# A change to a kernel

A Trainium2 kernel in raw Bass for eight cores. Each change is traced through the code before it is run; then its result is given, and at the end why.

## The inputs

From the reference program:

~~~python
D_MODEL = 1024
BATCH = 8
SEQ = 2048
DEPTH = 1
DEC_BATCH = 128
DEC_SEQ = 1
PAST_LEN = 16384
D_MIX = 2 * D_MODEL
SSD_WIDTH = (3 * D_MIX) // 4
SSD_HEAD_DIM = 64
SSD_HEADS = SSD_WIDTH // SSD_HEAD_DIM
SSD_GROUPS = 4
SSD_HEADS_PER_GROUP = SSD_HEADS // SSD_GROUPS
SSD_STATE = 64
SSD_CONV_W = 4
SSD_CHUNK = 128
CONV_DIM = SSD_WIDTH + 2 * SSD_GROUPS * SSD_STATE
POOL_WIDTH = D_MIX - SSD_WIDTH
POOL_WINDOWS = (2, 4, 8, 16)
POOL_GROUPS = len(POOL_WINDOWS)
POOL_GROUP_DIM = POOL_WIDTH // POOL_GROUPS
POOL_MAX = max(POOL_WINDOWS)
D_FF = 128 * ((8 * D_MODEL // 3 + 127) // 128)
FFN_CONV_W = 3
IN_COLS = SSD_WIDTH + CONV_DIM + SSD_HEADS + POOL_WIDTH
EPS = 1e-6
def setup_inputs(seed: int = 0) -> dict:
    key = jax.random.key(seed)
    ks = jax.random.split(key, 24)
    f32 = jnp.float32
    L = DEPTH
    def nrm(k, shape, scale):
        return jax.random.normal(k, shape, f32) * scale
    dt0 = jnp.exp(jax.random.uniform(ks[10], (L, SSD_HEADS), f32, math.log(1e-3), math.log(1e-1)))
    return {
        "x_prompt": nrm(ks[0], (BATCH, SEQ, D_MODEL), 1.0),
        "x_sample": nrm(ks[1], (DEC_BATCH, DEC_SEQ, D_MODEL), 1.0),
        "state_ssm": nrm(ks[2], (L, DEC_BATCH, SSD_HEADS, SSD_HEAD_DIM, SSD_STATE), 0.1),
        "state_conv": nrm(ks[3], (L, DEC_BATCH, SSD_CONV_W - 1, CONV_DIM), 1.0),
        "state_pool": nrm(ks[4], (L, DEC_BATCH, POOL_MAX - 1, POOL_WIDTH), 1.0),
        "state_ffn_conv": nrm(ks[5], (L, DEC_BATCH, FFN_CONV_W - 1, 2 * D_FF), 1.0),
        "norm1_w": 1.0 + nrm(ks[6], (L, D_MODEL), 0.02),
        "w_in": nrm(ks[7], (L, D_MODEL, IN_COLS), D_MODEL ** -0.5),
        "conv_w": nrm(ks[8], (L, SSD_CONV_W, CONV_DIM), SSD_CONV_W ** -0.5),
        "conv_b": nrm(ks[9], (L, CONV_DIM), 0.02),
        "dt_bias": dt0 + jnp.log(-jnp.expm1(-dt0)),
        "a_log": jnp.log(jax.random.uniform(ks[11], (L, SSD_HEADS), f32, 1.0, 16.0)),
        "d_skip": 1.0 + nrm(ks[12], (L, SSD_HEADS), 0.1),
        "ssd_norm_w": 1.0 + nrm(ks[13], (L, SSD_WIDTH), 0.02),
        "pool_w": nrm(ks[14], (L, POOL_GROUPS, POOL_GROUP_DIM, POOL_GROUP_DIM), POOL_GROUP_DIM ** -0.5),
        "pool_scale": 1.0 + nrm(ks[15], (L, POOL_WIDTH), 0.1),
        "w_out": nrm(ks[16], (L, D_MIX, D_MODEL), D_MIX ** -0.5),
        "norm2_w": 1.0 + nrm(ks[17], (L, D_MODEL), 0.02),
        "w_up": nrm(ks[18], (L, D_MODEL, 2 * D_FF), D_MODEL ** -0.5),
        "ffn_conv_w": nrm(ks[19], (L, FFN_CONV_W, 2 * D_FF), FFN_CONV_W ** -0.5),
        "ffn_conv_b": nrm(ks[20], (L, 2 * D_FF), 0.02),
        "w_down": nrm(ks[21], (L, D_FF, D_MODEL), D_FF ** -0.5),
        "final_norm_w": 1.0 + nrm(ks[22], (D_MODEL,), 0.02),
    }
~~~

## The kernel

This version passes the check below. Parts that the changes do not touch are left out, as marked.

~~~python
import contextlib
import numpy as np
import concourse.bass as bass
import concourse.mybir as mybir
from concourse.bass_utils import run_bass_kernel_spmd
F32 = mybir.dt.float32
BF16 = mybir.dt.bfloat16
AF = mybir.ActivationFunctionType
ALU = mybir.AluOpType
AX = mybir.AxisListType
NCORES = 8
D = 1024
SEQ = 2048
# ... lines 14 to 18 left out
SSDW = 1536
CONVD = 2048
POOLW = 512
DFF = 2816
INC = 4120
EPS = 1e-6
T1 = 256
T2 = 512
# ... lines 27 to 35 left out
    def did(self, *event):
        self.count += self.step
        self.table[event] = self.count
        return self.sem, self.step
    def after(self, *event):
        return self.sem, self.table.get(event, 1)
    def total(self):
        return self.sem, max(self.table.values(), default=1)
def bc(ap, shape):
    return ap.to_broadcast(list(shape))
def build_pass(table):
# ... lines 47 to 49 left out
    EI, EO = "ExternalInput", "ExternalOutput"
    x_p = dram("x_p", [SEQ, D], EI)
# ... lines 52 to 77 left out
    conv_p = dram("conv_p", [3, CONVD], EO)
    conv_s = dram("conv_s", [NS, 3, CONVD], EO)
    pool_p = dram("pool_p", [15, POOLW], EO)
# ... lines 81 to 83 left out
    x2s = dram("x2s", [SEQ + NS, D], "Internal")
# ... lines 85 to 89 left out
    st = contextlib.ExitStack()
    def signal(name, step=1):
        return Signal(nc, st, name, table, step)
    def sb(stack, name, shape, dt=F32):
        return stack.enter_context(nc.sbuf_tensor(name, list(shape), dt))
    ps = st.enter_context(nc.psum_tensor("ps", [128, 8, 512], F32))
    ident = sb(st, "ident", [128, 128])
# ... lines 97 to 108 left out
    n1w = vecA[:, 0:8]
    n2w = vecA[:, 8:16]
    ssdw = vecA[:, 96:108]
    pscale = vecA[:, 108:112]
    def cw(k, c):
        return vecA[:, 16 + k * 16 + c:17 + k * 16 + c]
# ... lines 115 to 145 left out
    proj_free = signal("proj_free")
    dt_mm = signal("dt_mm")
    cb_mmed = signal("cb_mmed")
    cb_act = signal("cb_act")
    chan_tr = signal("chan_tr")
    chan_act = signal("chan_act")
    chan_dve = signal("chan_dve")
    conv_act = signal("conv_act")
    conv_dve = signal("conv_dve")
    conv_pool = signal("conv_pool")
# ... lines 156 to 158 left out
    ssd_dve = signal("ssd_dve")
    ssd_pool = signal("ssd_pool")
    y_tr = signal("y_tr")
    y_act = signal("y_act")
    y_dve = signal("y_dve")
# ... lines 164 to 174 left out
    xin_ld = signal("xin_ld", 16)
    xres_ld = signal("xres_ld", 16)
    x2_st = signal("x2_st", 16)
# ... lines 178 to 184 left out
    f_norm_act = signal("f_norm_act")
    f_hn_tr = signal("f_hn_tr")
    f_hn_dve = signal("f_hn_dve")
# ... lines 188 to 204 left out
    tail_pe = signal("tail_pe")
    tail_act = signal("tail_act")
    tail_st = signal("tail_st", 16)
    ws = st.enter_context(contextlib.ExitStack())
    WA = sb(st, "WA", [128, 8 * INC + 16 * D], BF16)
# ... lines 210 to 216 left out
    up_at = 0
# ... lines 218 to 222 left out
    def w_up_of(kc, cc):
        b = up_block[cc]
        i = cc - UPB[b][0]
        return up_view[b][:, kc, i * 128:(i + 1) * 128]
# ... lines 227 to 232 stand in the diff
    junk = sb(ws, "junk", [128, D], BF16)
# ... lines 234 to 491 left out
            e.tensor_tensor(Tb[:, 0, :], B_r[:], C_r[:], ALU.mult).then_inc(*smp_dve.did("bc"))
# ... lines 493 to 514 left out
            e.tensor_tensor(y_tok[:], y_tok[:], zs[:], ALU.mult).then_inc(*smp_dve.did("gated"))
# ... lines 516 to 610 left out
# ... lines 611 to 617 stand in the diff
    halo = sb(pst, "halo", [128, 16, 3])
    x_tok = [sb(pst, f"x_tok{i}", [128, 2, SSDW], BF16) for i in range(2)]
    BT16 = sb(pst, "BT16", [128, 2, T1], BF16)
    Cz = [sb(pst, f"Cz{i}", [128, 4, T1], BF16) for i in range(2)]
    Bz = [sb(pst, f"Bz{i}", [128, 2, 4, 128], BF16) for i in range(2)]
    V = sb(pst, "V", [128, 4, 15 + T1])
# ... lines 624 to 637 left out
    zy = [sb(pst, f"zy{i}", [128, SSDW]) for i in range(2)]
# ... lines 639 to 642 left out
    H32 = sb(pst, "H32", [128, 768])
    H16 = sb(pst, "H16", [128, 768], BF16)
# ... lines 645 to 650 stand in the diff
    WIN = []
    for g in range(4):
        cur, lo = V[:, g, :], 0
        for s in range(g + 1):
# ... lines 655 to 657 left out
            SUMS.append((g, step, lo, cur, nxt))
            cur = nxt
# ... lines 660 to 676 stand in the diff
    def proj_bank(what, c, i):
        return 4 + PROJ.index((what, c, i)) % 2
    def await_bank(e, what, c, i):
        n = PROJ.index((what, c, i)) - 2
# ... lines 681 to 687 stand in the diff
        if event in sig.table:
            e.wait_ge(*sig.after(*event))
    with nc.Block() as block:
        def group_mm(e, c, i):
# ... lines 692 to 694 left out
            gi, vi = channels(c, i)
# ... lines 696 to 775 left out
        def state_mm(e, c, jj):
            if not is_chunk(c):
                return
# ... lines 779 to 784 stand in the diff
                g = 2 * jj + a
                m = e.matmul(ps[:, 6 + jj, 0:384], Bz[t % 2][:, j, g, :], xw[:, g * 384:(g + 1) * 384],
                             start=a == 0, stop=a == 1)
            m.then_inc(*ssd_mm.did(c, "state", jj))
# ... lines 789 to 805 left out
        def out_proj(e, c, lo, hi):
            if not is_chunk(c):
                return
            for i in range(lo, hi):
                hh, kc = i // 16, i % 16
                if i == 0:
# ... lines 812 to 827 stand in the diff
            wait(e, hn_dve, c - 1, half)
            wait(e, y_dve, c - 5, "ycat", 1 + half)
# ... lines 830 to 833 left out
        def chan_transpose(e, c, q):
# ... lines 835 to 847 stand in the diff
                    src = xc[(3 * t + q) % 2][:, i, :] if q < 3 else BT16[:, i, :]
                    m = e.transpose(psb[:, j * 512 + i * 128:j * 512 + (i + 1) * 128], src[:, j * 128:(j + 1) * 128], identb[:])
# ... lines 850 to 867 left out
        def pool_proj(e, c, half):
            if not is_chunk(c) or c % 2 == 0:
                return
            t = c // 2
            await_bank(e, "p", c, half)
            wait(e, win_dve, *((t,) if half else (t, 1, "m")))
            for g in (2 * half, 2 * half + 1):
                m = e.matmul(ps[:, proj_bank("p", c, half), (g % 2) * T1:(g % 2 + 1) * T1], pw16[:, g, :], mT16[:, g, :])
            m.then_inc(*pool_mm.did(t, half))
        def cb_mm(e, c):
            if not is_chunk(c):
                return
            t, j = c // 2, c % 2
            wait(e, chan_act, t, 15, 1)
            wait(e, chan_act, t, 13)
            wait(e, dt_dve, t + 1, "bias") if j else wait(e, dt_dve, t, "acum")
            wait(e, ssd_dve, c - 1, "state", 1)
            for g in range(4):
# ... lines 886 to 900 stand in the diff
                out_proj(e, c - 2, 5, 9)
                group_mm(e, c, 0)
# ... lines 903 to 920 left out
# ... lines 921 to 962 stand in the diff
# ... lines 963 to 966 left out
        def end_scales(e, c):
# ... lines 968 to 972 left out
            for a in range(2):
                src = sm[t % 2][a * 64:(a + 1) * 64, 2, :].rearrange("p (j jj x) -> p j jj x", j=2, jj=2)
                dst = cdecH[t % 2][a * 64:(a + 1) * 64, :, :].rearrange("p j (jj r) -> p j jj r", jj=2)
# ... lines 976 to 989 left out
        def group_tap(e, c, i):
# ... lines 991 to 993 left out
            gi, vi = channels(c, i)
            bank = proj_bank("g", c, i)
            wait(e, proj_mm, "g", c, i)
            if vi is not None:
                wait(e, win_pool, t, "shift", vi)
# ... lines 999 to 1017 stand in the diff
                wait(e, cb_mmed, 2 * t - 3)
                wait(e, init_pool, "Cz")
# ... lines 1020 to 1024 left out
            if q == 3:
                wait(e, cb_mmed, 2 * t - 1)
                wait(e, chan_tr, t - 1, 3)
                dst = BT16[:, gi - 12, :]
            else:
                m = 3 * t + q - 2
                wait(e, chan_tr, m // 3, m % 3)
                dst = xc[(3 * t + q) % 2][:, gi % 4, :]
            e.activation(dst, Acc[n % 6][:], AF.Silu, bias=cb(gi)).then_inc(*chan_act.did(t, gi))
        def chan_tok(e, c, q):
            t = next_tile(c)
            if t is None or q in (None, 3):
                return
            wait(e, chan_tr, t, q)
# ... lines 1039 to 1048 stand in the diff
            wait(e, y_act, c - 5, "sq", 1)
            wait(e, y_act, c - 6, "yn")
            wait(e, y_dve, c - 6, "yn")
# ... lines 1052 to 1058 stand in the diff
            wait(e, y_act, c - 1, "sq", 1)
            wait(e, y_dve, c - 1, "sq", 3)
            wait(e, norm_act, c + 4, "sq")
            e.activation(s, s, AF.Ln, bias=eps_t[:], scale=1.0).then_inc(*norm_act.did(c, "ln"))
# ... lines 1063 to 1069 stand in the diff
        def y_scale(e, c, g):
# ... lines 1071 to 1099 left out
        def y_square(e, c, g):
            if not is_chunk(c):
                return
            wait(e, y_dve, c, "gated", g)
            wait(e, norm_act, c + 4, "sq") if g == 0 else wait(e, y_act, c, "sq", 0)
            e.activation(junk[:, 0:384], zy[c % 2][:, g * 384:(g + 1) * 384], AF.Square, scale=384 ** -0.5,
                         accum_out=ss[(c + 1) % 2][:, g:g + 1]).then_inc(*y_act.did(c, "sq", g))
        def pool_scale_out(e, c, half):
            if not is_chunk(c) or c % 2 == 0:
                return
            t = c // 2
            wait(e, pool_mm, t, half)
            wait(e, out_mm, c - 2, 1)
            for g in (2 * half, 2 * half + 1):
                m = e.activation(ycatP[:, g, :], ps[:, proj_bank("p", c, half), (g % 2) * T1:(g % 2 + 1) * T1], AF.Copy,
                                 scale=pscale[:, g:g + 1])
            m.then_inc(*proj_free.did("p", c, half))
        def cb_copy(e, c):
            if not is_chunk(c):
                return
# ... lines 1120 to 1136 stand in the diff
                group_tap(e, c, 1)
                decay_exp(e, c, 4)
# ... lines 1139 to 1146 stand in the diff
                hn_scale(e, c + 4)
                gate_silu(e, c, 1)
                group_tap(e, c, 4)
# ... lines 1150 to 1183 stand in the diff
            t = c // 2
            wait(e, ssd_act, t, "sm")
            wait(e, ssd_pool, c - 3, "xw")
            e.tensor_tensor(w2[t % 2][:], sm[t % 2][:, 1, :], dt_tok[t % 2][:], ALU.mult).then_inc(*ssd_dve.did(t, "w2"))
# ... lines 1188 to 1212 left out
        def conv(e, c, pair):
# ... lines 1214 to 1217 left out
            for k in range(3):
                for i in pair:
                    n = n0 + i
                    if k:
                        e.wait_ge(*conv_dve.after(n, k - 1))
# ... lines 1223 to 1229 stand in the diff
                return
            blk = zy[c % 2][:, b * 512:(b + 1) * 512]
            wait(e, ssd_mm, c, "ydiag", 2 * b + 1)
            wait(e, proj_free, "z", c - 1, b)
            e.tensor_tensor(blk, ps[:, y_bank(c, b), :], blk, ALU.mult).then_inc(*y_dve.did(c, "gated", b))
        def y_square2(e, c, g):
            if not is_chunk(c):
                return
            wait(e, y_dve, c, "gated", 2)
            wait(e, y_dve, c - 1, "sq", 3) if g == 2 else wait(e, y_dve, c, "sq", 2)
            yg = zy[c % 2][:, g * 384:(g + 1) * 384]
            e.scalar_tensor_tensor(junkB[:], yg, 1.0 / 384, yg, ALU.mult, ALU.mult,
                                   accum_out=ss[(c + 1) % 2][:, g:g + 1]).then_inc(*y_dve.did(c, "sq", g))
# ... lines 1243 to 1250 left out
        def y_evict(e, c, b):
            if not is_chunk(c):
                return
            wait(e, y_tr, c, b)
            wait(e, out_mm, c - 1, 1)
            e.tensor_tensor(ycatS[:, b * 4:b * 4 + 4, :], ps[:, 2 + b % 2, :].rearrange("p (k t) -> p k t", k=4),
                            bc(ssdw[:, b * 4:b * 4 + 4].unsqueeze(2), [128, 4, 128]),
                            ALU.mult).then_inc(*y_dve.did(c, "ycat", b))
# ... lines 1259 to 1265 left out
        def residual(e, c, hh):
            if not is_chunk(c):
                return
            e.wait_ge(*xres_ld.after(c))
            wait(e, out_mm, c, hh)
# ... lines 1271 to 1277 stand in the diff
            wait(e, proj_mm, "g", c - 5, 9)
# ... lines 1279 to 1285 stand in the diff
            if t is None or c % 2 == 0:
                return
            wait(e, chan_tr, t, 3)
            wait(e, ssd_mm, 2 * t - 3, "state", 1)
            wait(e, init_pool, "Bz")
            src = ps[:, 6, :].bitcast(BF16).rearrange("p (j x) -> p j x", j=2)
            for q in range(4):
                i, a = q // 2, q % 2
                m = e.tensor_copy(Bz[t % 2][:, :, q, a * 64:(a + 1) * 64], src[:, :, i * 128 + a * 64:i * 128 + (a + 1) * 64])
                m.then_inc(*chan_dve.did(t, "Bz") if q == 3 else chan_dve.did(t, "Bz", q))
# ... lines 1296 to 1349 left out
        def _(e):
            for h in range(H):
                e.tensor_scalar(Dmat[:, h, :], ident[:], D_bc[:, h:h + 1], None, ALU.mult).then_inc(*init_dve.did(h))
# ... lines 1353 to 1364 stand in the diff
                gated(e, c, 1)
                mix(e, c, 4)
                mix(e, c, 5)
                conv(e, c, (0, 1))
# ... lines 1369 to 1393 stand in the diff
            if not 0 <= n < 16 * NT1:
                return
            wait(e, conv_dve, n - 4, 2)
# ... lines 1397 to 1407 stand in the diff
            t, j = c // 2, c % 2
            wait(e, ssd_dve, t, "w2")
            wait(e, chan_act, t, "tok", 2)
            wait(e, ssd_mm, c - 1, "state", 1)
            e.tensor_tensor(xw[:].rearrange("p (h d) -> p h d", h=H), x_tok[t % 2][:, j, :].rearrange("p (h d) -> p h d", h=H),
                            heads(w2[t % 2][:, j * H:(j + 1) * H], H), ALU.mult).then_inc(*ssd_pool.did(c, "xw"))
        def decay_state(e, c):
            if not is_chunk(c):
                return
            t, j = c // 2, c % 2
            wait(e, ssd_act, t, "cdecH")
            wait(e, ssd_dve, c - 1, "state", 1)
            wait(e, ssd_act, c - 1, "H16")
            wait(e, init_pool, "H32")
            Hv = H32[:].rearrange("p (h d) -> p h d", d=P)
            e.tensor_tensor(Hv, Hv, heads(cdecH[t % 2][:, j, :], 12), ALU.mult).then_inc(*ssd_pool.did(c, "decay"))
# ... lines 1424 to 1446 left out
        def _(e):
# ... lines 1448 to 1457 left out
            for c in SLOTS:
                t = next_tile(c)
                if not is_chunk(c) and t is None:
                    continue
# ... lines 1462 to 1474 stand in the diff
                        window_shift(e, c, 0)
                        window_shift(e, c, 2)
                    elif i == 7:
                        window_shift(e, c, 1)
                        window_shift(e, c, 3)
            wait(e, proj_mm, "z", NCH - 2, 2)
            wait(e, proj_mm, "g", NCH - 3, 9)
# ... lines 1482 to 1516 stand in the diff
    ws.close()
    fst = contextlib.ExitStack()
    w_dn_sb = sb(fst, "w_dn_sb", [128, 22, D], BF16)
# ... lines 1520 to 1535 stand in the diff
# ... lines 1536 to 1542 left out
    SJ = 4
# ... lines 1544 to 1553 left out
    with nc.Block() as block:
        def load_rows(e, t, j):
# ... lines 1556 to 1562 stand in the diff
        def load_residual(e, t, j):
            n = 128 if j < SJ else NS
# ... lines 1565 to 1570 left out
            r0 = t * T2 + j * 128
            e.dma_start(out=xr[0:n, j % 2, :], in_=x2s[r0:r0 + n, :]).then_inc(*xr_ld[j % 2].did(t, j))
        def store_rows(e, t, j):
            n = 128 if j < SJ else NS
            r0 = t * T2 + j * 128
# ... lines 1576 to 1610 left out
        def tap(e, t, fc, half, k):
            cc = 22 * half + fc
            if k == 0:
                e.wait_ge(*up_act.after(t, fc, half, "tap"))
                e.wait_ge(*up_pool.after(t, fc, half, "load"))
            else:
                e.wait_ge(*up_dve.after(t, fc, half, 0))
# ... lines 1618 to 1624 stand in the diff
                                ps[:, 2 * (j % 2) + half, 0:4 * n].rearrange("p (k t) -> p k t", k=4),
                                bc(n2w[:, half * 4:half * 4 + 4].unsqueeze(2), [128, 4, n]),
                                ALU.mult).then_inc(*f_hn_dve.did(t, j, half))
# ... lines 1628 to 1640 left out
        def hn_transpose2(e, t, j, n):
            e.wait_ge(*f_norm_act.after(t, j, "xn"))
            for half in range(2):
                b = 2 * (j % 2) + half
                if j >= 2:
                    e.wait_ge(*f_hn_dve.after(t, j - 2, half))
                elif t:
                    e.wait_ge(*up_act.after(t - 1, 20 + half, j, "tap"))
                for q in range(4):
                    kc = half * 4 + q
                    tr = e.transpose(ps[:, b, q * n:(q + 1) * n], xb[0:n, j % 2, kc * 128:(kc + 1) * 128], ident[0:n, 0:n])
                tr.then_inc(*f_hn_tr.did(t, j, half))
        def down(e, t, j):
            n = 128 if j < SJ else NS
            for hh in range(2):
# ... lines 1656 to 1664 left out
                for fc in range(22):
                    if j == 0 and hh == 0 and fc >= 16:
                        e.wait_ge(*up_dve.after(t, fc, "act"))
                    m = e.matmul(ps[0:n, b, :], actT[:, fc, j * 128:j * 128 + n] if j < SJ else actS[:, fc, :],
                                 w_dn_sb[:, fc, hh * 512:(hh + 1) * 512], start=fc == 0, stop=fc == 21)
# ... lines 1670 to 1677 stand in the diff
                    load_rows(e, t + 1, 0)
                    load_rows(e, t + 1, 1)
# ... lines 1680 to 1707 left out
        def _(e):
# ... lines 1709 to 1714 left out
            for t in range(NT2):
                for fc in range(22):
                    for half in range(2):
                        cc = 22 * half + fc
                        if fc >= 2:
                            e.wait_ge(*up_dve.after(t, fc - 2, half, 1))
                            e.wait_ge(*up_pool.after(t, fc - 2, half, "save"))
                        elif t:
# ... lines 1723 to 1730 stand in the diff
                        e.wait_ge(*up_act.after(t, fc, half, "raw"))
                        e.wait_ge(*up_pool.after(t, fc, half, "load"))
# ... lines 1733 to 1740 stand in the diff
                        cc = 22 * half + fc
# ... lines 1742 to 1770 left out
            for b in range(2):
                e.wait_ge(*row_tr.after("s", b))
                w = 512 if b == 0 else 256
                e.activation(rows_s[:, 4 * b:4 * b + w // 128, :].rearrange("p i c -> p (i c)"), ps[:, b, 0:w],
                             AF.Copy).then_inc(*row_act.did("s", b))
            e.wait_ge(*row_tr.after("p"))
            e.activation(rows_p[0:88, :], ps[0:88, 2, 0:128], AF.Copy).then_inc(*row_act.did("p"))
            e.dma_start(out=ffn_s[:, 0, :], in_=st_ffn[:, 1, :]).then_inc(*ffn_old_st.did())
            for j in range(1, 5):
# ... lines 1780 to 1787 stand in the diff
# ... lines 1788 to 1830 left out
# ... lines 1831 to 1838 stand in the diff
                    for q in range(11):
                        if q % 4 == 0:
                            e.wait_ge(*dn_dve.after(t - 1, 2 if q == 8 else 3, "add", q // 4 % 2))
# ... lines 1842 to 1848 stand in the diff
                        if t == 0:
                            e.wait_ge(*w_up_in[up_block[cc]].after())
# ... lines 1851 to 1857 stand in the diff
                        if fc == 0:
                            e.wait_ge(*stf_dve.total())
                        for half in range(2):
                            cc = 22 * half + fc
# ... lines 1862 to 1948 left out
~~~

## The check

Each version is built for the chip and then run in the instruction-level simulator with its race detector on. The run must end, and the outputs must be finite and agree with the reference within bounds. A version can fail by a data race, a semaphore race, a deadlock, NaN or inf, wrong values, a read of memory that it has not written, or a refusal by the build. The simulator fills memory that was never written with NaN and refuses most reads of bytes that still belong to an earlier tile.

## Change 1, to the kernel above

~~~diff
--- before.py
+++ after.py
@@ -227,6 +227,7 @@
     def load_up(e, b):
         lo, hi = UPB[b]
         e.dma_start(out=up_view[b], in_=w_up_v[:, :, lo * 128:hi * 128]).then_inc(*w_up_in[b].did())
+    hnA = sb(st, "hnA", [128, 2, 8, T1], BF16)
     w_in_sb = WA[:, 0:8 * INC].rearrange("p (k c) -> p k c", k=8)
     w_out_sb = WA[:, 8 * INC:8 * INC + 16 * D].rearrange("p (k c) -> p k c", k=16)
     pw16 = sb(ws, "pw16", [128, 4, 128], BF16)
@@ -611,7 +612,7 @@
     sst.close()
     pst = contextlib.ExitStack()
     xin = sb(pst, "xin", [128, D])
-    hnT = [sb(pst, f"hnT{i}", [128, 8, T1], BF16) for i in range(2)]
+    hnT = [hnA[:, i] for i in range(2)]
     Rst = [sb(pst, f"Rst{i}", [128, 3 + T1]) for i in range(4)]
     Acc = [sb(pst, f"Acc{i}", [128, T1]) for i in range(6)]
     xc = [sb(pst, f"xc{i}", [128, 4, T1], BF16) for i in range(2)]
@@ -645,6 +646,9 @@
     ycatS = sb(pst, "ycatS", [128, 12, 128], BF16)
     ycatP = sb(pst, "ycatP", [128, 4, T1], BF16)
     xres = sb(pst, "xres", [128, D])
+    tail_conv = [x_tok[0][:].rearrange("p j c -> p (j c)").bitcast(F32)[:, q * 512:(q + 1) * 512] for q in range(3)]
+    tail_conv.append(Cz[0][:].rearrange("p g t -> p (g t)").bitcast(F32))
+    tail_pool = Bz[0][:].rearrange("p j g n -> p (j g n)").bitcast(F32)
     L = 15 + T1
     NCH = SEQ // 128
     SUMS = []
@@ -660,17 +664,20 @@
         WIN.append(cur)
     LASTSUM = [0, 2, 5, 9]
     SLOTS = range(-4, NCH + 1)
+    CONV_ORDER = (14, 15, 0, 1, 2, 3, 4, 5, 12, 13, 6, 7, 8, 9, 10, 11)
     def heads(v, n):
         return bc(v.unsqueeze(2), [128, n, P])
     def is_chunk(c):
         return 0 <= c < NCH
+    def is_normed(c):
+        return 0 <= c < NCH + 4
     def next_tile(c):
         t = c // 2 + 1
         return t if 0 <= t < NT1 else None
     PROJ = []
     for c in SLOTS:
         for what, i in (("g", 0), ("g", 1), ("z", 0), ("g", 2), ("p", 0), ("g", 3), ("z", 1), ("g", 4), ("g", 5), ("z", 2),
-                        ("g", 6), ("p", 1), ("g", 7), ("g", 8), ("g", 9)):
+                        ("g", 6), ("g", 7), ("p", 1), ("g", 8), ("g", 9)):
             if (what == "g" and next_tile(c) is not None) or (what == "z" and is_chunk(c + 1)) or \
                     (what == "p" and is_chunk(c) and c % 2):
                 PROJ.append((what, c, i))
@@ -681,7 +688,7 @@
         if n >= 0:
             wait(e, proj_free, *PROJ[n])
     def channels(c, i):
-        return (8 * (c % 2) + i, None) if i < 8 else (None, 2 * (c % 2) + i - 8)
+        return (CONV_ORDER[8 * (c % 2) + i], None) if i < 8 else (None, 2 * (c % 2) + i - 8)
     def y_bank(c, b):
         return (3 * c + b) % 2
     def wait(e, sig, *event):
@@ -779,6 +786,7 @@
             t, j = c // 2, c % 2
             wait(e, res_dve, c - 2, jj)
             wait(e, cb_act, c)
+            wait(e, chan_act, t, "tok", 2)
             wait(e, chan_dve, t, "Bz")
             wait(e, ssd_pool, c, "xw")
             for a in range(2):
@@ -812,16 +820,16 @@
                     wait(e, y_dve, c, "ycat", 2)
                     wait(e, proj_free, "p", c | 1, 1)
                     wait(e, ssd_dve, c + 1, "state", 0)
-                    wait(e, chan_act, (c + 1) // 2 + 1, "tok", 0)
-                    wait(e, chan_dve, (c + 1) // 2 + 1, "Bz") if c % 2 == 0 else None
+                    wait(e, chan_act, (c + 1) // 2 + 1, "tok", (c + 1) % 2)
                 elif i == 16:
                     wait(e, cb_act, c + 2)
+                    wait(e, chan_act, (c + 2) // 2, "tok", 2)
                 lhs = ycatS[:, kc, :] if kc < 12 else ycatP[:, kc - 12, c % 2 * 128:(c % 2 + 1) * 128]
                 m = e.matmul(ps[:, 6 + hh, :], lhs, w_out_sb[:, kc, hh * 512:(hh + 1) * 512], start=kc == 0, stop=kc == 15)
                 if kc == 15:
                     m.then_inc(*out_mm.did(c, hh))
         def hn_transpose(e, c, half):
-            if not is_chunk(c):
+            if not is_normed(c):
                 return
             if half == 0:
                 wait(e, norm_act, c, "xn")
@@ -835,13 +843,15 @@
             t = next_tile(c)
             if t is None or q is None:
                 return
-            psb = ps[:, 6, :].bitcast(BF16)
-            if q < 2:
+            psb = ps[:, 7 if q == 2 else 6, :].bitcast(BF16)
+            if q == 2:
+                wait(e, cb_act, c + 1)
+            elif q == 1:
+                wait(e, chan_dve, t, "Bz")
+            else:
                 wait(e, ssd_dve, c, "state", 0)
-                wait(e, chan_dve, t - 1, "Bz")
-                wait(e, chan_act, t, "tok", q - 1)
-            else:
-                wait(e, chan_act, t, "tok", q - 1)
+                wait(e, chan_act, t - 1, "tok", 1)
+                wait(e, chan_act, t, "tok", 0)
             for i in range(4 if q < 3 else 2):
                 wait(e, chan_act, t, 4 * q + i)
                 for j in range(2):
@@ -886,15 +896,26 @@
                 m = e.matmul(ps[:, 7, g * 128:(g + 1) * 128], BT16[:, g // 2, j * 128:(j + 1) * 128],
                              Cz[t % 2][:, g, j * 128:(j + 1) * 128])
             m.then_inc(*cb_mmed.did(c))
+        def tail_transposes(e):
+            e.wait_ge(*conv_pool.total())
+            e.wait_ge(*proj_free.total())
+            for q in range(5):
+                wait(e, tail_act, "conv", q - 2)
+                for i in range(4):
+                    if q < 4:
+                        m = e.transpose(ps[0:3, 4 + q % 2, i * 128:(i + 1) * 128], halo[:, q * 4 + i, :], ident[:])
+                    else:
+                        m = e.transpose(ps[0:15, 4, i * 128:(i + 1) * 128], V[:, i, T1:T1 + 15], ident[:])
+                m.then_inc(*tail_pe.did(*(("conv", q) if q < 4 else ("pool",))))
         @block.tensor
         def _(e):
             for c in SLOTS:
                 decay_mm(e, c, 0)
                 decay_mm(e, c, 1)
-                cb_mm(e, c)
                 yoff_mm(e, c, 0)
                 yoff_mm(e, c, 1)
                 out_proj(e, c - 2, 0, 5)
+                chan_transpose(e, c - 1, 2 if c % 2 == 0 else None)
                 decay_mm(e, c, 2)
                 yadd_mm(e, c, 0)
                 ydiag_mm(e, c, 0)
@@ -921,42 +942,34 @@
                 y_transpose(e, c - 1, 0)
                 group_mm(e, c, 2)
                 y_transpose(e, c - 1, 1)
+                pool_proj(e, c, 0)
+                group_mm(e, c, 3)
                 state_mm(e, c, 0)
                 state_mm(e, c, 1)
-                pool_proj(e, c, 0)
-                group_mm(e, c, 3)
                 gate_mm(e, c, 1)
                 y_transpose(e, c - 1, 2)
                 group_mm(e, c, 4)
                 hn_transpose(e, c + 4, 0)
                 group_mm(e, c, 5)
-                chan_transpose(e, c, c % 2)
+                chan_transpose(e, c, 3 if c % 2 else None)
                 gate_mm(e, c, 2)
                 hn_transpose(e, c + 4, 1)
                 group_mm(e, c, 6)
-                pool_proj(e, c, 1)
-                chan_transpose(e, c, 2 if c % 2 else None)
                 group_mm(e, c, 7)
                 small_mm(e, c)
+                pool_proj(e, c, 1)
                 group_mm(e, c, 8)
-                chan_transpose(e, c, 3 if c % 2 else None)
+                cb_mm(e, c + 1)
+                chan_transpose(e, c, c % 2)
                 group_mm(e, c, 9)
+                if c == NCH:
+                    tail_transposes(e)
+            for q in range(6):
+                wait(e, ssd_dve, NCH - 1, "state", 1)
+                wait(e, tail_act, "pool")
+                wait(e, tail_act, "state", q - 2)
+                e.transpose(ps[:, 4 + q % 2, 0:128], H32[:, q * 128:(q + 1) * 128], ident[:]).then_inc(*tail_pe.did("state", q))
             out_proj(e, NCH - 1, 0, 32)
-            for q in range(4):
-                e.wait_ge(*(proj_free.total() if q < 2 else tail_act.after("conv", q - 2)))
-                e.wait_ge(*conv_pool.total())
-                for i in range(4):
-                    m = e.transpose(ps[0:3, 4 + q % 2, i * 128:(i + 1) * 128], halo[:, q * 4 + i, :], ident[:])
-                m.then_inc(*tail_pe.did("conv", q))
-            e.wait_ge(*tail_act.after("conv", 2))
-            e.wait_ge(*proj_free.total())
-            for i in range(4):
-                m = e.transpose(ps[0:15, 4, i * 128:(i + 1) * 128], V[:, i, T1:T1 + 15], ident[:])
-            m.then_inc(*tail_pe.did("pool"))
-            for q in range(6):
-                e.wait_ge(*(ssd_dve.after(NCH - 1, "state", 1) if q < 2 else tail_act.after("state", q - 2)))
-                e.wait_ge(*y_dve.after(NCH - 1, "gated", 2))
-                e.transpose(ps[:, q % 2, 0:128], H32[:, q * 128:(q + 1) * 128], ident[:]).then_inc(*tail_pe.did("state", q))
         def exp_sums(e, c):
             if c % 2 or not is_chunk(c):
                 return
@@ -999,19 +1012,19 @@
                 wait(e, init_pool, "V")
                 e.activation(V[:, vi, 15:15 + T1], ps[:, bank, 0:T1], AF.Copy).then_inc(*proj_free.did("g", c, i))
                 return
-            n = 16 * t + gi
+            n = 16 * t + 8 * (c % 2) + i
             wait(e, conv_dve, n - 4, 2)
             wait(e, conv_pool, n - 4, "save")
             e.activation(Rst[n % 4][:, 3:3 + T1], ps[:, bank, 0:T1], AF.Copy).then_inc(*conv_act.did(n, "raw"))
-            m = n - 6
-            wait(e, chan_act, m // 16, m % 16, *((1,) if m % 16 >= 14 else ()))
+            old = CONV_ORDER[(n - 6) % 16]
+            wait(e, chan_act, (n - 6) // 16, old, *((1,) if old >= 14 else ()))
             e.activation(Acc[n % 6][:], ps[:, bank, 0:T1], AF.Copy, scale=cw(3, gi)).then_inc(*proj_free.did("g", c, i))
         def group_silu(e, c, i):
             t = next_tile(c)
-            gi = 8 * (c % 2) + i
             if t is None:
                 return
-            n, q = 16 * t + gi, gi // 4
+            n, gi = 16 * t + 8 * (c % 2) + i, CONV_ORDER[8 * (c % 2) + i]
+            q = gi // 4
             wait(e, conv_dve, n, 2)
             if gi >= 14:
                 wait(e, ssd_mm, 2 * t - 3, "yoff", 2)
@@ -1039,10 +1052,10 @@
             wait(e, ssd_mm, 2 * t - 3, "ydiag", 5)
             wait(e, ssd_pool, 2 * t - 3, "xw")
             e.activation(x_tok[t % 2][:, :, q * 512:(q + 1) * 512],
-                         ps[:, 6, :].bitcast(BF16).rearrange("p (j x) -> p j x", j=2),
+                         ps[:, 7 if q == 2 else 6, :].bitcast(BF16).rearrange("p (j x) -> p j x", j=2),
                          AF.Copy).then_inc(*chan_act.did(t, "tok", q))
         def hn_square(e, c):
-            if not is_chunk(c):
+            if not is_normed(c):
                 return
             e.wait_ge(*xin_ld.after(c))
             wait(e, norm_act, c - 1, "sq")
@@ -1052,7 +1065,7 @@
             wait(e, norm_act, c - 2, "xn")
             e.activation(junk[:], xin[:], AF.Square, scale=D ** -0.5, accum_out=ss[c % 2][:, 4:5]).then_inc(*norm_act.did(c, "sq"))
         def rstd(e, c):
-            cols = slice(0 if is_chunk(c - 1) else 4, 5 if is_chunk(c + 4) else 4)
+            cols = slice(0 if is_chunk(c - 1) else 4, 5 if is_normed(c + 4) else 4)
             if cols.start == cols.stop:
                 return
             s = ss[c % 2][:, cols]
@@ -1063,7 +1076,7 @@
             e.wait_ge(*norm_act.after(c, "ln"))
             e.activation(s, s, AF.Exp, scale=-0.5).then_inc(*norm_act.did(c, "rstd"))
         def hn_scale(e, c):
-            if not is_chunk(c):
+            if not is_normed(c):
                 return
             wait(e, norm_act, c - 4, "rstd")
             e.activation(xin[:], xin[:], AF.Copy, scale=ss[c % 2][:, 4:5]).then_inc(*norm_act.did(c, "xn"))
@@ -1120,17 +1133,27 @@
             wait(e, cb_mmed, c)
             wait(e, ssd_dve, c - 1, "M", 5)
             e.activation(CBsb[:].rearrange("p g l -> p (g l)"), ps[:, 7, :], AF.Copy).then_inc(*cb_act.did(c))
+        def tail_rows(e):
+            for q in range(4):
+                e.wait_ge(*tail_pe.after("conv", q))
+                e.activation(tail_conv[q][0:3, :], ps[0:3, 4 + q % 2, :], AF.Copy).then_inc(*tail_act.did("conv", q))
+            e.wait_ge(*tail_pe.after("pool"))
+            e.activation(tail_pool[0:15, :], ps[0:15, 4, :], AF.Copy).then_inc(*tail_act.did("pool"))
         @block.scalar
         def _(e):
             for c in SLOTS:
                 exp_sums(e, c)
                 decay_exp(e, c, 0)
-                cb_copy(e, c)
+                group_tap(e, c - 1, 8)
                 decay_exp(e, c, 1)
+                group_tap(e, c - 1, 9)
+                chan_tok(e, c - 1, 2 if c % 2 == 0 else None)
                 end_scales(e, c)
-                hn_square(e, c + 4)
+                y_square(e, c - 1, 0)
+                y_square(e, c - 1, 1)
                 decay_exp(e, c, 2)
                 group_tap(e, c, 0)
+                hn_square(e, c + 4)
                 rstd(e, c)
                 decay_exp(e, c, 3)
                 y_scale(e, c - 1, 1)
@@ -1139,8 +1162,12 @@
                 decay_exp(e, c, 5)
                 softplus(e, c)
                 gate_silu(e, c, 0)
+                if c % 2:
+                    group_silu(e, c - 1, 6)
+                if c % 2:
+                    group_silu(e, c - 1, 7)
+                group_tap(e, c, 2)
                 group_silu(e, c, 0)
-                group_tap(e, c, 2)
                 group_silu(e, c, 1)
                 pool_scale_out(e, c, 0)
                 group_tap(e, c, 3)
@@ -1150,34 +1177,25 @@
                 group_silu(e, c, 2)
                 group_silu(e, c, 3)
                 group_tap(e, c, 5)
-                chan_tok(e, c, c % 2)
                 group_silu(e, c, 4)
                 gate_silu(e, c, 2)
                 group_silu(e, c, 5)
                 group_tap(e, c, 6)
-                pool_scale_out(e, c, 1)
-                chan_tok(e, c, 2 if c % 2 else None)
                 state_cast(e, c)
                 group_tap(e, c, 7)
-                y_square(e, c, 0)
-                y_square(e, c, 1)
-                group_tap(e, c, 8)
-                group_silu(e, c, 6)
-                group_tap(e, c, 9)
-                group_silu(e, c, 7)
-            stage = zy[0]
-            for q in range(4):
-                e.wait_ge(*tail_pe.after("conv", q))
-                if q:
-                    e.wait_ge(*tail_st.after("conv", q - 1))
-                e.activation(stage[0:3, 0:512], ps[0:3, 4 + q % 2, :], AF.Copy).then_inc(*tail_act.did("conv", q))
-            e.wait_ge(*tail_pe.after("pool"))
-            e.wait_ge(*tail_st.after("conv", 3))
-            e.activation(stage[0:15, 0:512], ps[0:15, 4, :], AF.Copy).then_inc(*tail_act.did("pool"))
-            e.wait_ge(*tail_st.after("pool"))
+                pool_scale_out(e, c, 1)
+                cb_copy(e, c + 1)
+                chan_tok(e, c, c % 2)
+                if c % 2:
+                    group_silu(e, c, 6)
+                if c % 2:
+                    group_silu(e, c, 7)
+                if c == NCH:
+                    tail_rows(e)
             for q in range(6):
                 e.wait_ge(*tail_pe.after("state", q))
-                e.activation(stage[:, q * 128:(q + 1) * 128], ps[:, q % 2, 0:128], AF.Copy).then_inc(*tail_act.did("state", q))
+                e.wait_ge(*y_tr.after(NCH - 1, 2))
+                e.activation(zy[1][:, q * 128:(q + 1) * 128], ps[:, 4 + q % 2, 0:128], AF.Copy).then_inc(*tail_act.did("state", q))
         def chunk_scales(e, c):
             if c % 2 or not is_chunk(c):
                 return
@@ -1223,7 +1241,7 @@
                     else:
                         wait(e, proj_free, "g", c, i)
                         wait(e, conv_pool, n, "load")
-                    e.scalar_tensor_tensor(Acc[n % 6][:], Rst[n % 4][:, k:k + T1], cw(k, n % 16), Acc[n % 6][:],
+                    e.scalar_tensor_tensor(Acc[n % 6][:], Rst[n % 4][:, k:k + T1], cw(k, CONV_ORDER[n % 16]), Acc[n % 6][:],
                                            ALU.mult, ALU.add).then_inc(*conv_dve.did(n, k))
         def gated(e, c, b):
             if not is_chunk(c):
@@ -1271,7 +1289,7 @@
             e.tensor_tensor(xres[:, hh * 512:(hh + 1) * 512], ps[:, 6 + hh, :], xres[:, hh * 512:(hh + 1) * 512],
                             ALU.add).then_inc(*res_dve.did(c, hh))
         def hn_evict(e, c, half):
-            if not is_chunk(c):
+            if not is_normed(c):
                 return
             t, j = c // 2, c % 2
             wait(e, hn_tr, c, half)
@@ -1279,7 +1297,7 @@
             wait(e, proj_mm, "z", c - 5, 2)
             e.tensor_tensor(hnT[t % 2][:, half * 4:half * 4 + 4, j * 128:(j + 1) * 128],
                             ps[:, 3 - half, :].rearrange("p (k t) -> p k t", k=4),
-                            bc(n1w[:, half * 4:half * 4 + 4].unsqueeze(2), [128, 4, 128]),
+                            bc((n1w if c < NCH else n2w)[:, half * 4:half * 4 + 4].unsqueeze(2), [128, 4, 128]),
                             ALU.mult).then_inc(*hn_dve.did(c, half))
         def b_evict(e, c):
             t = next_tile(c)
@@ -1353,12 +1371,12 @@
             for c in SLOTS:
                 chunk_scales(e, c)
                 y_off(e, c, 0)
+                mix(e, c, 0)
                 y_off(e, c, 1)
-                mix(e, c, 0)
                 mix(e, c, 1)
                 gated(e, c, 0)
+                mix(e, c, 2)
                 y_scale2(e, c - 1)
-                mix(e, c, 2)
                 y_off(e, c, 2)
                 mix(e, c, 3)
                 residual(e, c - 2, 0)
@@ -1369,25 +1387,25 @@
                 residual(e, c - 2, 1)
                 gated(e, c, 2)
                 y_evict(e, c - 1, 0)
+                y_evict(e, c - 1, 1)
+                window_mean(e, c, 0)
+                window_mean(e, c, 2)
                 conv(e, c, (2, 3))
-                y_evict(e, c - 1, 1)
                 state_add(e, c, 0)
                 state_add(e, c, 1)
                 y_evict(e, c - 1, 2)
-                window_mean(e, c, 0)
-                window_mean(e, c, 2)
                 dt_split(e, c)
                 conv(e, c, (4, 5))
                 hn_evict(e, c + 4, 0)
-                y_square2(e, c, 2)
-                y_square2(e, c, 3)
-                hn_evict(e, c + 4, 1)
                 window_mean(e, c, 1)
                 window_mean(e, c, 3)
+                hn_evict(e, c + 4, 1)
+                b_evict(e, c)
                 conv(e, c, (6, 7))
                 dt_bias_add(e, c)
                 dt_sums(e, c)
-                b_evict(e, c)
+                y_square2(e, c, 2)
+                y_square2(e, c, 3)
             residual(e, NCH - 1, 0)
             residual(e, NCH - 1, 1)
         def history_load(e, n):
@@ -1397,11 +1415,11 @@
             wait(e, conv_pool, n - 4, "save")
             wait(e, conv_pool, n - 16, "save")
             wait(e, init_pool, "halo")
-            e.tensor_copy(Rst[n % 4][:, 0:3], halo[:, n % 16, :]).then_inc(*conv_pool.did(n, "load"))
+            e.tensor_copy(Rst[n % 4][:, 0:3], halo[:, CONV_ORDER[n % 16], :]).then_inc(*conv_pool.did(n, "load"))
         def history_save(e, n):
             wait(e, conv_act, n, "raw")
             e.wait_ge(*conv_pool.after(n, "load"))
-            e.tensor_copy(halo[:, n % 16, :], Rst[n % 4][:, T1:T1 + 3]).then_inc(*conv_pool.did(n, "save"))
+            e.tensor_copy(halo[:, CONV_ORDER[n % 16], :], Rst[n % 4][:, T1:T1 + 3]).then_inc(*conv_pool.did(n, "save"))
         def weigh_x(e, c):
             if not is_chunk(c):
                 return
@@ -1462,13 +1480,15 @@
                 j = c % 2
                 n0 = 16 * t + 8 * j if t is not None else 0
                 ng = 8 if t is not None else 0
+                decay_state(e, c)
+                if j:
+                    weigh_x(e, c)
                 for i in range(10):
                     if i < ng:
                         history_save(e, n0 + i)
                         history_load(e, n0 + i + 4)
-                    if i == 1:
+                    if i == 0 and j == 0:
                         weigh_x(e, c)
-                        decay_state(e, c)
                     for n in ((0, 3), (1, 4), (2, 5), (6, 7), (8, 9), (), (), (), (), ())[i]:
                         window_sum(e, c, n)
                     if i == 5:
@@ -1482,35 +1502,37 @@
             wait(e, dt_mm, NT1 - 1, "dt")
             for b in range(UP_EARLY):
                 load_up(e, b)
-        def rows_io(e, c):
-            rows = slice(c * 128, (c + 1) * 128)
+        def rows_in(e, c):
             wait(e, x2_st, c - 1)
             wait(e, win_dve, 0)
-            e.dma_start(out=xres[:], in_=x_p[rows, :]).then_inc(*xres_ld.did(c))
+            e.dma_start(out=xres[:], in_=x_p[c * 128:(c + 1) * 128, :]).then_inc(*xres_ld.did(c))
+        def rows_out(e, c):
             wait(e, res_dve, c, 1)
-            e.dma_start(out=x2s[rows, :], in_=xres[:]).then_inc(*x2_st.did(c))
+            e.dma_start(out=x2s[c * 128:(c + 1) * 128, :], in_=xres[:]).then_inc(*x2_st.did(c))
         @block.sync
         def _(e):
             for c in SLOTS:
-                if is_chunk(c + 4):
+                if is_normed(c + 4):
                     wait(e, hn_tr, c + 3, 1)
-                    e.dma_start(out=xin[:], in_=x_p[(c + 4) * 128:(c + 5) * 128, :]).then_inc(*xin_ld.did(c + 4))
+                    wait(e, x2_st, c + 4 - NCH)
+                    r0 = (c + 4) % NCH * 128
+                    e.dma_start(out=xin[:], in_=(x_p if c + 4 < NCH else x2s)[r0:r0 + 128, :]).then_inc(*xin_ld.did(c + 4))
                 if is_chunk(c - 2):
-                    rows_io(e, c - 2)
-            rows_io(e, NCH - 1)
-            stage = zy[0]
+                    rows_in(e, c - 2)
+                    rows_out(e, c - 2)
+            rows_in(e, NCH - 1)
             for q in range(4):
                 e.wait_ge(*tail_act.after("conv", q))
-                e.dma_start(out=conv_p[:, q * 512:(q + 1) * 512],
-                            in_=stage[0:3, 0:512]).then_inc(*tail_st.did("conv", q))
+                e.dma_start(out=conv_p[:, q * 512:(q + 1) * 512], in_=tail_conv[q][0:3, :]).then_inc(*tail_st.did("conv", q))
             e.wait_ge(*tail_act.after("pool"))
-            e.dma_start(out=pool_p[:, :], in_=stage[0:15, 0:512]).then_inc(*tail_st.did("pool"))
+            e.dma_start(out=pool_p[:, :], in_=tail_pool[0:15, :]).then_inc(*tail_st.did("pool"))
             for q in range(6):
                 e.wait_ge(*tail_act.after("state", q))
                 for a in range(2):
                     h0 = 12 * (q // 3) + 6 * a + (q % 3) * 2
                     e.dma_start(out=ssm_p[h0:h0 + 2].rearrange("h p n -> (h p) n"),
-                                in_=stage[:, q * 128 + a * 64:q * 128 + (a + 1) * 64]).then_inc(*tail_st.did("state", q, a))
+                                in_=zy[1][:, q * 128 + a * 64:q * 128 + (a + 1) * 64]).then_inc(*tail_st.did("state", q, a))
+            rows_out(e, NCH - 1)
             e.wait_ge(*tail_st.total())
             e.wait_ge(*x2_st.total())
     pst.close()
@@ -1520,16 +1542,15 @@
     halo2 = sb(fst, "halo2", [128, 44, 2])
     ssq2 = sb(fst, "ssq2", [128, 8])
     fnw_bc = sb(fst, "fnw_bc", [128, D])
-    hn2T = WA[:, up_at:up_at + 8 * T2].rearrange("p (k t) -> p k t", k=8)
     hnS = sb(fst, "hnS", [128, 8, NS], BF16)
     R = sb(fst, "R", [128, 4, 2 + T2])
     A = sb(fst, "A", [128, 6, T2])
     actT = sb(fst, "actT", [128, 22, T2], BF16)
     actS = sb(fst, "actS", [128, 22, NS], BF16)
     xb = sb(fst, "xb", [128, 2, D])
-    xr = sb(fst, "xr", [128, 2, D])
+    xr = WA[:, up_at:up_at + 4 * D].bitcast(F32).rearrange("p (a b) -> p a b", a=2)
     junk2 = R[:, 1::2, 0:T2]
-    stf_in = xr[:].rearrange("p a b -> p (a b)")[:, 0:11 * 128].rearrange("p (q c) -> p q c", q=11)
+    stf_in = xr.rearrange("p a b -> p (a b)")[:, 0:11 * 128].rearrange("p (q c) -> p q c", q=11)
     stfT = xb[:].rearrange("p a b -> p (a b)")[:, 0:44 * NS * 2]
     stfV = stfT.rearrange("p (c b k) -> p c b k", c=44, b=NS)
     Aflat = A[:].rearrange("p a b -> p (a b)")
@@ -1556,7 +1577,7 @@
             n = 128 if j < SJ else NS
             if j >= 2:
                 e.wait_ge(*f_hn_tr.after(t, j - 2, 1))
-            elif t:
+            elif t > 1:
                 e.wait_ge(*f_hn_tr.after(t - 1, j + 2, 1))
             r0 = t * T2 + j * 128
             e.dma_start(out=xb[0:n, j % 2, :], in_=x2s[r0:r0 + n, :]).then_inc(*xb_ld[j % 2].did(t, j))
@@ -1618,7 +1639,7 @@
             e.scalar_tensor_tensor(At(half, fc), Rt(half, fc)[:, k:k + T2], fw(k, cc), At(half, fc),
                                    ALU.mult, ALU.add).then_inc(*up_dve.did(t, fc, half, k))
         def hn_evict2(e, t, j, n):
-            dst = hn2T[:, :, j * 128:j * 128 + n] if j < SJ else hnS[:]
+            dst = hnA[:, j // 2, :, j % 2 * 128:j % 2 * 128 + n] if j < SJ else hnS[:]
             for half in range(2):
                 e.wait_ge(*f_hn_tr.after(t, j, half))
                 e.tensor_tensor(dst[:, half * 4:half * 4 + 4, :],
@@ -1670,8 +1691,6 @@
                 m.then_inc(*dn_mm.did(t, j, hh))
         @block.sync
         def _(e):
-            for j in range(4):
-                load_rows(e, 0, j)
             e.dma_start(out=fnw_bc[:], in_=final_norm_w.partition_broadcast(128)).then_inc(*fnw_in.did())
             for t in range(NT2):
                 if t < LAST:
@@ -1723,8 +1742,6 @@
                             e.wait_ge(*up_dve.after(t - 1, 20 + fc, half, 1))
                             if fc == 1:
                                 e.wait_ge(*dn_act.after(t - 1, 3, "sq"))
-                        elif fc == 1:
-                            e.wait_ge(*f_norm_act.after(0, 3, "sq"))
                         if t:
                             e.wait_ge(*up_pool.after(t - 1, fc, half, "save"))
                         e.tensor_copy(Rt(half, fc)[:, 0:2], halo2[:, cc, :]).then_inc(*up_pool.did(t, fc, half, "load"))
@@ -1733,8 +1750,6 @@
                         e.tensor_copy(halo2[:, cc, :], Rt(half, fc)[:, T2:T2 + 2]).then_inc(*up_pool.did(t, fc, half, "save"))
         @block.scalar
         def _(e):
-            for j in range(4):
-                norm_rows(e, 0, j, 128)
             for t in range(NT2):
                 for fc in range(22):
                     for half in range(2):
@@ -1780,8 +1795,6 @@
                 final_rstd(e, LAST, j)
         @block.vector
         def _(e):
-            for j in range(4):
-                hn_evict2(e, 0, j, 128)
             for t in range(NT2):
                 if t == LAST:
                     for i in range(3):
@@ -1831,8 +1844,6 @@
             final_rows(e, LAST, SJ)
         @block.tensor
         def _(e):
-            for j in range(4):
-                hn_transpose2(e, 0, j, 128)
             for t in range(NT2):
                 if t == LAST:
                     e.wait_ge(*stf_ld.total())
@@ -1842,7 +1853,8 @@
                         e.transpose(ps[:, 4 + q // 4, q % 4 * 128:(q % 4 + 1) * 128], stf_in[:, q, :],
                                     ident[:]).then_inc(*stf_tr.did(q))
                     e.wait_ge(*f_hn_dve.after(t, SJ, 1))
-                e.wait_ge(*f_hn_dve.after(t, 3, 1))
+                if t:
+                    e.wait_ge(*f_hn_dve.after(t, 3, 1))
                 for fc in range(22):
                     for half in range(2):
                         cc = 22 * half + fc
@@ -1851,7 +1863,7 @@
                         if fc >= 2:
                             e.wait_ge(*up_act.after(t, fc - 2, half, "tap"))
                         for kc in range(8):
-                            m = e.matmul(ps[:, 2 * half + fc % 2, :], w_up_of(kc, cc), hn2T[:, kc, :],
+                            m = e.matmul(ps[:, 2 * half + fc % 2, :].rearrange("p (a b) -> p a b", a=2), w_up_of(kc, cc), hnA[:, :, kc, :],
                                          start=kc == 0, stop=kc == 7)
                         m.then_inc(*up_mm.did(t, fc, half))
                     if t == LAST:
~~~

### Trace

1. Hunks in diff order.
- `hnA` [128,2,8,256] bf16 goes into the outer stack; `hnT[i]` becomes `hnA[:, i]`.
- `tail_conv` and `tail_pool` are f32 views of `x_tok[0]`, `Cz[0]`, `Bz[0]`.
- `CONV_ORDER` permutes conv channels; `is_normed` extends norm chunks to 0..19; `PROJ` swaps g7 and p1.
- PE: the q=2 transpose moves to bank 7 and to the next slot; `cb_mm(c+1)` moves to the slot end; the tail transposes move.
- ACT: taps 8 and 9, `y_square` and part of the silus are deferred; the tail no longer stages in `zy[0]`.
- DVE: evictions, means and squares are reordered, and n2w is used for c >= 16. Pool: halo index, `decay_state` first.
- Sync: `xin` loads x2s rows for c 16..19; `rows_io` is split.
- Phase 2: `xr` moves into WA, `hn2T` is dropped, t=0 normalisation is removed, and `up` matmuls read `hnA`.

2. Space. `hnA` takes 2·8·256·2 = 8192 B, what the two `hnT` took in phase 1. In phase 2 it stays live, but `xr` (2·1024·4 = 8192 B) leaves `fst`, so the sum is unchanged. The new `xr` takes 4·D = 4096 bf16 elements of WA, exactly the old `8 * T2`. With 45056 elements of w_up this ends at 49152 of 49344. The sample stage gains 8 KiB; its total cannot be formed.

3. Does the permuted conv keep one channel per index? Tap uses n = 16t + 8(c%2) + i with `gi = CONV_ORDER[...]`; conv uses `cw(k, CONV_ORDER[n % 16])`; load and save use `halo[:, CONV_ORDER[n % 16], :]`. The list holds 0..15 once each. The tail reads halo by channel, so conv_p is in order.

4. Does Acc reuse survive the deferred silus? In an odd slot, tap 0 has n = 16t+8 and waits for the silu of 16t+2, done in the even slot. Tap 2 needs 16t+4, also done there. Taps 4 and 5 need 16t+6 and 16t+7, which are `group_silu(e, c - 1, 6)` and 7, issued before tap 2. Tap 7 needs 16t+9, issued before it. The even slot's tap 0 needs index 10 of the previous tile. The `old` event names the matching channel, with `1` for 14 and 15. No ACT wait on a silu that ACT issues later appears.

5. xc ping-pong: ch 4,5 wait `chan_tr(t-1, 2)`, on PE early in slot 2t-2; their silus are in slot 2t-1. ch 8..11 wait `chan_tr(t, 0)`, at the end of 2t-2. Both precede.

6. Bank 6. q=0 waits for state 0 and tok (t-1,1); q=3 waits for tok (t,0) and state 0; q=1 waits for `Bz`. The next `out_proj` at i=0 waits for tok `(c + 1) % 2`: 0 after an even slot, 1 after an odd one. Since q=1 follows `Bz`, dropping the Bz wait is covered.

7. Bank 7. `cb_mm(c+1)` waits for `ssd_dve` (c,"state",1). q=2 in even slot c waits for `cb_act` c. `out_proj` at i=16 and `state_mm` wait for tok 2. On ACT, `cb_copy(c+1)` follows tap 7, and its DVE conditions come earlier. `cb_mm` of even chunk 2t needs channel 13, silued at index 1 of slot 2t-1. That closes the chain without a cycle.

8. Projection banks: PE issues g6, g7, p1, g8, g9, matching the new `PROJ`. g9 waits for p1, freed by `pool_scale_out(e, c, 1)` before the slot ends. Next slot's g0 waits for g8, freed by the deferred tap after `decay_exp(e, c, 0)`, whose matmul stands first on PE.

9. Can the earlier means block DVE? Pool's i=2 step runs `history_load(n0+6)`, which waits `conv_dve` (n0+2, 2), then `window_sum` 2 and 5. `window_mean(e, c, 2)` now precedes `conv(e, c, (2, 3))`. If it waited for sum 5 of the same slot, this would be a cycle. `window_mean` and `window_sum` are left out, so whether a mean takes sums from its own slot or an earlier one is not shown. This stays open as the largest deadlock risk, not a finding.

10. Extended norm. Slots 12..15 handle c = 16..19. Sync waits `x2_st` (c-16), stored many slots before, then loads x2s row block c-16. `hn_evict(16)` waits g 11 and z 11; `hn_evict(19)` waits z 14, since g 14 does not exist. Tile 7's group matmuls come in slots 12 and 13, so they precede z 14 on PE, whose matmuls the Trainium skill states start and complete in program order. `rstd` uses `is_normed(c + 4)`, so column 4 is scaled. The layout of c=16..19 in `hnA` is slots 0,0,1,1 with halves 0,1,0,1.

11. `y_square(c-1)` writes `ss[c % 2]` columns 0,1 before `rstd(c)` and waits for `norm_act` c+3, already issued. The scratch `junk` is protected by `hn_square`'s wait on `y_act` (c-5,"sq",1), now issued before it.

12. Tail. `x_tok[0]`, `Cz[0]`, `Bz[0]` belong to even tiles, last tile 6, chunks 12 and 13. PE's tail transposes come in slot 16, after state 13; `state_mm(13)` waited for Pool's xw. Views: 3072 bf16 make three 512-column f32 rows; 1024 bf16 make 512. Banks 4 and 5 are guarded by `tail_act` (q-2) and "pool". `zy[1]` held chunk 15 and is rewritten after `y_tr` (15,2). `rows_in(15)` is issued before the tail stores, so `residual(15)` has its data; `rows_out(15)` follows them without a circular wait.

13. Phase 2. The `up` matmul output [128,2,256] matches `hnA[:, :, kc, :]`; 512 columns fit one bank. At t=1, `hn_evict2` overwrites `hnA` after transposes which PE issued behind the t=0 matmuls. `load_rows` for t=1, j<2 no longer waits for absent t=0 events (`elif t > 1`), and xb has no earlier reader. The removed wait on `f_norm_act` (0,3,"sq") guarded `junk2`, which t=0 no longer writes at the start. Other waits on t=0 events in `norm_rows` are left out.

14. x_tok columns from tok 2 now arrive in the even chunk's own slot. `state_mm` gained a wait for tok 2; the head waits of `ydiag_mm` are left out.

15. Weighing. The printed lines show no fault; each moved producer has a wait in front of its reader. The riskiest new access is phase 1's write of x2 rows' norm into `hnA`, closed by `wait(e, x2_st, c + 4 - NCH)` and the z wait. The open risk is step 9, a deadlock over window means, then unseen waits for tok 2. The forecast is that the version passes, with deadlock as the likeliest failure.

Verdict before the run: it passes the check (chance of passing: 66 in 100).

### Result

The version deadlocked.

~~~text
DeadlockException: Deadlock detected!
simulate(): machine quiescent with 5 timeline(s) still parked — deadlock:
  Core 0: ACT waits for PE, PE waits for ACT.
  Core 0: ACT is stuck at I-7443 (EventSemaphore, just before kernel.py:1054): chan_tr (Sem135) is 0 and must be >= 1. PE I-976 (Matmult, kernel.py:859) would add 1, but comes 12 instructions after I-964, where PE is stuck; 31 more instructions would add to it.
  Core 0: PE is stuck at I-964 (EventSemaphore, just before kernel.py:859): chan_act (Sem136) is 8 and must be >= 9. ACT I-7444 (Activation, kernel.py:1054) would add 1, but comes 1 instruction after I-7443, where ACT is stuck; 159 more instructions would add to it.
  Core 0: PL is stuck at I-12754 (EventSemaphore, just before kernel.py:1422): conv_act (Sem138) is 8 and must be >= 9. ACT I-7454 (Activation, kernel.py:1018) would add 1, but comes 11 instructions after I-7443, where ACT is stuck; 119 more instructions would add to it.
  Core 0: DVE is stuck at I-10241 (EventSemaphore, just before kernel.py:1244): proj_free (Sem131) is 8 and must be >= 11. ACT I-7447 (Activation, kernel.py:1013) would add 1, but comes 4 instructions after I-7443, where ACT is stuck; 215 more instructions would add to it.
  Core 0: SP is stuck at I-14248 (EventSemaphore, just before kernel.py:1519): hn_tr (Sem151) is 6 and must be >= 8. PE I-1055 (Matmult, kernel.py:840) would add 1, but comes 91 instructions after I-964, where PE is stuck; 33 more instructions would add to it.
~~~

## Trying a fix

ACT stands before the copy at line 1054, `chan_tok`, with `chan_tr` at 0 of 1. PE stands before the transpose at line 859 with `chan_act` at 8 of 9, and the ninth increment is that same copy. In slot -2 the call is `chan_transpose(e, c, c % 2)` with q = 0 and t = 0. Its new `else:` branch serves q = 0 and q = 3 alike, so `wait(e, chan_act, t, "tok", 0)` also holds q = 0, although tok (0, 0) is the copy of this very transpose. Pool, DVE and SP wait behind the pair. A repair must make q = 0 wait for the previous tile's copy (t - 1, 1) only, and leave (t, 0) to q = 3. The q = 1 and q = 2 branches name no copy of their own.

~~~diff
--- before.py
+++ after.py
@@ -851,6 +851,5 @@
             else:
                 wait(e, ssd_dve, c, "state", 0)
-                wait(e, chan_act, t - 1, "tok", 1)
-                wait(e, chan_act, t, "tok", 0)
+                wait(e, chan_act, t, "tok", 0) if q else wait(e, chan_act, t - 1, "tok", 1)
             for i in range(4 if q < 3 else 2):
                 wait(e, chan_act, t, 4 * q + i)
~~~

Transpose q = 0 no longer needs its own copy, and bank 6 stays guarded: q = 3 waits for tok (t, 0), which ACT issues after tok (t - 1, 1). No space or count changes. The hidden risk is the window mean that now precedes `conv(e, c, (2, 3))`: if it takes sum 5 from its own slot, Pool and DVE block each other. Unseen waits around the moved tail and norm rows weigh less. Chance of passing: 58 in 100.

The patched version deadlocked.

~~~text
DeadlockException: Deadlock detected!
simulate(): machine quiescent with 5 timeline(s) still parked — deadlock:
  Core 0: DVE waits for PL, PL waits for DVE.
  Core 0: DVE is stuck at I-10496 (EventSemaphore, just before kernel.py:1355): win_pool (Sem156) is 7 and must be >= 8. PL I-12925 (TensorTensor, kernel.py:1455) would add 1, but comes 8 instructions after I-12917, where PL is stuck; 100 more instructions would add to it.
  Core 0: PL is stuck at I-12917 (EventSemaphore, just after kernel.py:1421): conv_dve (Sem139) is 78 and must be >= 83. DVE I-10504 (TensorScalarPtr, kernel.py:1243) would add 1, but comes 8 instructions after I-10496, where DVE is stuck; 305 more instructions would add to it.
[cut]
~~~

### A second try, on top of the first

The first fault is gone and another that it hid now shows. DVE waits near line 1355 for `win_pool` 8 at 7; Pool waits for `conv_dve` 83 at 78. Each conv index adds three, so 78 means that indices 0 to 25 are done, and 83 is index 26, tap 2, in `conv(e, c, (2, 3))` in slot 1. Pool's step i = 2 runs `history_load(n0 + 6)`, which needs it, before sums 2 and 5. Change 1 put `window_mean(e, c, 2)`, which likely waits for sum 5, ahead of that conv. The mean has to follow the conv. The history load's `Rst` wait is needed. `window_mean(e, c, 0)` likely needs only sum 0, at step 0, behind `conv(e, c, (0, 1))`.

~~~diff
--- before.py
+++ after.py
@@ -1389,6 +1389,6 @@
                 y_evict(e, c - 1, 1)
                 window_mean(e, c, 0)
+                conv(e, c, (2, 3))
                 window_mean(e, c, 2)
-                conv(e, c, (2, 3))
                 state_add(e, c, 0)
                 state_add(e, c, 1)
~~~

With conv indices 2 and 3 issued first, Pool passes its i = 2 load and runs sum 5, which then releases the mean. `pool_proj` half 0 still names the mean of group 1, not this one, so PE's third group is not held. Means 1 and 3 already stand behind `conv(e, c, (4, 5))`. Later faults may still be hidden: the tail, the norm rows of chunks 16 to 19 and phase 2 have not run yet. Chance of passing: 66 in 100.

The patched version passed the check.

The pass confirms that moving the mean of group 2 behind `conv(e, c, (2, 3))` opens the cycle; the patched version was not run on a chip. It cures both faults and gives up that mean's earlier place; group 0's keeps it. "The mean has to follow the conv" is too strong: likely, sums 2 and 5 ahead of the i = 2 load would also serve. That `window_mean` takes sum 5 for group 2 is inferred: its lines are left out, but the printed `LASTSUM = [0, 2, 5, 9]` points to it, and the pass shows that DVE was held at this mean and not at that of group 0.

## Why change 1 failed

The rule that decides both faults comes from the code: a wait cannot be met by an increment that depends on that wait. Before change 1, q = 0 named `"tok", q - 1`, an event -1 that `wait` skips because it does not exist. The mean of group 2 stood behind `conv(e, c, (2, 3))`, on which Pool's i = 2 `history_load` waits.

A chip would hang too: the Trainium skill lists unsatisfiable semaphore waits among the causes of hangs.

The trace in hindsight. Step 6 went wrong. It states "q=0 waits for state 0 and tok (t-1,1); q=3 waits for tok (t,0) and state 0", assigning one tok wait to each q. The printed branch is a plain `else` with no test of q between its waits. What each wait seemed meant for was taken as what it does.

Substituting q = 0 at the first trip, c = -2, and reading `wait(e, chan_tr, t, q)` in `chan_tok` would have shown the cycle.

Step 9 named the second cycle, lines and all, and left it open because `window_mean` and `window_sum` are left out. The second run settled it: it was a fault. The printed lines gave a sign of it, since change 1 moved the mean ahead of the conv while Pool's list kept sum 5, the entry of `LASTSUM` for group 2, at i = 2, behind the load.

Step 15's "no fault" falls with step 6. Its likeliest failure, deadlock, was right, but the verdict weighed an open cycle too lightly. The patched version keeps the rest of the reordering.

To carry over. When a change merges branches of a helper called with several indices, substitute each index into every wait of its branch, and check that the awaited event is not produced downstream of that same call. When it moves a reader ahead of other work on its engine, check that the producer does not wait for that work.
